# A change to a kernel

A Trainium2 kernel in raw Bass. Each change is traced through the code before it is run; then its result is given, and at the end why.

## The inputs

From the reference program:

~~~python
D_MODEL = 1024
BATCH = 1
SEQ = 1024
DEPTH = 1
GRID_W = 64
WIN_R = 8
WIN_C = 16
NA_HEADS = 8
NA_HEAD_DIM = D_MODEL // 16
NA_WIDTH = NA_HEADS * NA_HEAD_DIM
GLA_HEADS = 4
GLA_DK = D_MODEL // 16
GLA_DV = D_MODEL // 8
GLA_KEY_WIDTH = GLA_HEADS * GLA_DK
GLA_VAL_WIDTH = GLA_HEADS * GLA_DV
GLA_RANK = 16
GLA_TAU = 16.0
HGRN_HEADS = 4
HGRN_DK = 128
HGRN_DV = D_MODEL // 8
HGRN_KEY_WIDTH = HGRN_HEADS * HGRN_DK
HGRN_VAL_WIDTH = HGRN_HEADS * HGRN_DV
CHUNK = 16
N_BRANCHES = 3
PROJ_SIZES = (NA_WIDTH, NA_WIDTH, NA_WIDTH,
              GLA_KEY_WIDTH, GLA_KEY_WIDTH, GLA_VAL_WIDTH, GLA_VAL_WIDTH, 2 * GLA_RANK,
              HGRN_KEY_WIDTH, 2 * HGRN_KEY_WIDTH, HGRN_VAL_WIDTH, HGRN_VAL_WIDTH,
              N_BRANCHES * D_MODEL)
PROJ_WIDTH = sum(PROJ_SIZES)
FFN_HIDDEN = ((8 * D_MODEL // 3 + 255) // 256) * 256
N_MOD = 6
RMS_EPS = 1e-6
NEG_INF = -1e30
F_FLOOR = 1e-30
kernel_name = 'hybrid_na_gla_hgrn2_encoder'
_drawn_inputs = setup_inputs
def setup_inputs(seed: int = 0) -> dict:
    key = jax.random.key(seed)
    ks = jax.random.split(key, 24)
    nrm = lambda k, shape, scale: jax.random.normal(k, shape, jnp.float32) * scale
    return {
        'x': nrm(ks[0], (BATCH, SEQ, D_MODEL), 1.0),
        'c': nrm(ks[1], (BATCH, D_MODEL), 1.0),
        'w_ada': nrm(ks[2], (DEPTH, D_MODEL, N_MOD * D_MODEL), D_MODEL ** -0.5),
        'b_ada': nrm(ks[3], (DEPTH, N_MOD * D_MODEL), 0.02),
        'norm1_w': 1.0 + nrm(ks[4], (DEPTH, D_MODEL), 0.02),
        'w_in': nrm(ks[5], (DEPTH, D_MODEL, PROJ_WIDTH), D_MODEL ** -0.5),
        'na_rpb': nrm(ks[6], (DEPTH, NA_HEADS, 2 * WIN_R - 1, 2 * WIN_C - 1), 0.1),
        'gla_lr_up': nrm(ks[7], (DEPTH, 2, GLA_RANK, GLA_KEY_WIDTH), GLA_RANK ** -0.5),
        'gla_lr_bias': nrm(ks[8], (DEPTH, 2, GLA_KEY_WIDTH), 0.02),
        'gla_norm_w': 1.0 + nrm(ks[9], (DEPTH, GLA_DV), 0.02),
        'hgrn_lb_logits': nrm(ks[10], (DEPTH, 2 * HGRN_KEY_WIDTH), 1.0),
        'hgrn_norm_w': 1.0 + nrm(ks[11], (DEPTH, HGRN_DV), 0.02),
        'w_proj_na': nrm(ks[12], (DEPTH, NA_WIDTH, D_MODEL), NA_WIDTH ** -0.5),
        'w_proj_gla': nrm(ks[13], (DEPTH, GLA_VAL_WIDTH, D_MODEL), GLA_VAL_WIDTH ** -0.5),
        'w_proj_hgrn': nrm(ks[14], (DEPTH, HGRN_VAL_WIDTH, D_MODEL), HGRN_VAL_WIDTH ** -0.5),
        'w_out': nrm(ks[15], (DEPTH, D_MODEL, D_MODEL), D_MODEL ** -0.5),
        'norm2_w': 1.0 + nrm(ks[16], (DEPTH, D_MODEL), 0.02),
        'w_ffn_gate': nrm(ks[17], (DEPTH, D_MODEL, FFN_HIDDEN), D_MODEL ** -0.5),
        'w_ffn_up': nrm(ks[18], (DEPTH, D_MODEL, FFN_HIDDEN), D_MODEL ** -0.5),
        'w_ffn_down': nrm(ks[19], (DEPTH, FFN_HIDDEN, D_MODEL), FFN_HIDDEN ** -0.5),
        'final_norm_w': 1.0 + nrm(ks[20], (D_MODEL,), 0.02),
    }
def setup_inputs(seed=0):
    import zlib
    import numpy as np
    out = dict(_drawn_inputs(seed))
    spreads = {}
    factors = {'norm1_w': 4.489,
     'na_rpb': 79.175,
     'gla_lr_bias': 22.076,
     'gla_norm_w': 25.45,
     'hgrn_norm_w': 26.31,
     'norm2_w': 17.354,
     'final_norm_w': 24.605}
    for name, (base, spread) in spreads.items():
        noise = np.random.default_rng([zlib.crc32(name.encode()), seed]).standard_normal(out[name].shape)
        drawn = base * np.exp(spread * noise) if base else spread * noise
        out[name] = __import__('jax').numpy.asarray(drawn.astype(out[name].dtype))
    for name, factor in factors.items():
        out[name] = (out[name] * factor).astype(out[name].dtype)
    return out
~~~

## The kernel

This version passes the check below. Parts that the changes do not touch are left out, as marked.

~~~python
import concourse.bass as bass
from concourse import mybir
from contextlib import ExitStack
F32 = mybir.dt.float32
F32R = mybir.dt.float32r
U8 = mybir.dt.uint8
ACT = mybir.ActivationFunctionType
ALU = mybir.AluOpType
P = 128
D_MODEL = 1024
T = 1024
KD = 8
HALF = 512
NC = 8
LEVELS = [64, 32, 16, 8, 4, 2, 1]
NQ = 2 * len(LEVELS)
NADA = 16
EPS = 1e-6
F_FLOOR = 1e-30
LN_SPLIT = 2.0 ** -50
KF = 11
# ... lines 22 to 40 stand in the diff
    "diff_ready": (0, dict(hgrn_in=2, hgrn=NQ + 2, hgrn_last=NQ, gla=2 + NQ)),
    "exp_ready": (0, dict(hgrn=2 + NQ, gla=2 + NQ)),
    "ksum_ready": (0, dict(hgrn=1)),
    "kdec_ready": (0, dict(hgrn=2, gla=2)),
# ... lines 45 to 51 left out
    "acc_ready": (0, dict(out=2, dn1=2)),
    "sum_done": (0, dict(n2=1, fin=1)),
    "rstd_ready": (0, dict(pre=1, n2=1, fin=1)),
    "norm_ready": (0, dict(pre=8, n2=8, fin=8)),
# ... lines 56 to 78 stand in the diff
    "y_st1": (0, dict(out=1, dn0=1)),
    "out_st": (0, dict(fin=8)),
}
# ... lines 82 to 87 stand in the diff
    for name, (first, per) in PLAN.items():
        n, base[name] = first, {}
        for st in TRIPS:
            base[name][st] = n
            n += TRIPS[st] * per.get(st, 0)
    ctx = ExitStack()
    with ctx:
        sems = {k: ctx.enter_context(nc.semaphore(k)) for k in PLAN if k != "tile"}
        sem = lambda name: ctx.enter_context(nc.semaphore(name))
# ... lines 97 to 108 left out
        pool_step, dve_step = sem("pool_step"), sem("dve_step")
        lr_ld = sem("lr_ld")
        cmask_ld = sem("cmask_ld")
        class Pass:
            def __init__(self, e, stage, i=0):
                self.e, self.st, self.i, self.n = e, stage, i, {}
            def at(self, name, n):
                return base[name][self.st] + PLAN[name][1].get(self.st, 0) * self.i + n
            def up(self, name):
                self.n[name] = self.n.get(name, 0) + 1
                return sems[name]
            def wait(self, name, n):
                v = self.at(name, n)
                if isinstance(v, int) and v <= 0:
                    return
                self.e.wait_ge(sems[name], v)
            def wait_dma(self, name, n):
                v = self.at(name, n) * 16
                if isinstance(v, int) and v <= 0:
                    return
                self.e.wait_ge(sems[name], v)
            def tile(self, j):
                return self.at("tile", j)
            def tile_half(self, j):
                b, k = base["tile"][self.st], TILES[self.st]
                return b // 2 + (k // 2) * self.i + j // 2
            def wait_evac(self, j):
                self.e.wait_ge(tile_free[j % 2], self.tile_half(j) + 1)
            def wait_tile(self, j):
                self.e.wait_ge(tile_done, self.tile(j) + 1)
            def free_tile(self, ins, j):
                ins.then_inc(tile_free[j % 2], 1)
                self.wait_evac(j)
            def own(self, ins, name):
                ins.then_inc(self.up(name), 1)
                self.e.wait_ge(sems[name], self.at(name, self.n[name]))
            def free(self, ins, name, use):
                ins.then_inc(sems[name], 1)
                self.e.wait_ge(sems[name], self.at(name, use + 1))
            def end(self):
                for k, v in self.n.items():
                    TALLY[(k, self.st)] = v
# ... lines 151 to 154 left out
        def at(name, offset, shape, dt=F32):
# ... lines 156 to 162 left out
        WR = sb("WR", [P, 2, 2, KF, P], F32R)
        RAW = sb("RAW", [P, 2, KF, P])
        hs_at = place[0]
        HS = sb("HS", [P, 16, T], F32R)
# ... lines 167 to 169 left out
        BIG = at("BIG", z_at, [P, 24, T], F32R)
        px_at = z_at + 22 * T * 4
        PX = at("PX", px_at, [P, 2, NC, P + 1])
        CB = at("CB", px_at + 2 * NC * (P + 1) * 4, [P, T])
        LR = at("LR", px_at + (2 * NC * (P + 1) + T) * 4, [32, T])
        sb("rest_of_LR", [P, 16])
        PRM = sb("PRM", [P, NPRM])
        MOD = sb("MOD", [P, 48])
        SCL = sb("SCL", [P, 2, KD])
        MT = sb("MT", [P, 8])
# ... lines 180 to 182 left out
        CM = sb("CM", [P, 2, P])
        LUP = sb("LUP", [32, 2, P])
        AN = sb("AN", [P, 2, NC])
        SM = sb("SM", [P, 16])
        MASKF = at("MASKF", hs_at + 10 * T * 4, [P, len(LEVELS), P])
        ONES, IDENT = CM[:, 0, :], CM[:, 1, :]
        zt = lambda k: ZT[:, k, :]
        PD = [ctx.enter_context(nc.psum_tensor(f"PD{j}", [P, T], F32)) for j in range(2)]
        PG = ctx.enter_context(nc.psum_tensor("PG", [P, T], F32))
        PM = ctx.enter_context(nc.psum_tensor("PM", [P, T], F32))
        gates_dr = nc.dram_tensor("gates_scratch", [24, P, T], F32).ap()
        o_dr = nc.dram_tensor("o_scratch", [12, P, T], F32).ap()
        y_dr = nc.dram_tensor("y_scratch", [8, P, T], F32).ap()
        lr_dr = nc.dram_tensor("lr_scratch", [32, T], F32).ap()
        bias_dr = nc.dram_tensor("bias_scratch", [8, P, 14 * 64], F32).ap()
        Q, K0, K1, F0, F1, V, G = range(7)
        XB = [7, 8, 9, 10]
        A0, VT0, KT0, KT1, QD0, QD1, S0, S1, GB = 11, 12, 13, 14, 15, 16, 17, 18, 19
        LNX = KT1
        QRAW = KT0
        gV = [K1, V]
        gG = [G, 19]
# ... lines 205 to 208 left out
        def px_view(d, s):
            lo = 1 - d
            nb = P // (2 * s)
            v = PX[:, d, :, lo:lo + P].rearrange("p c (b t) -> p c b t", t=2 * s)
            r = PX[:, d, :, s:s + 2 * s * (nb - 1) + 1:2 * s] if nb > 1 else PX[:, d, :, s:s + 1]
            r = r.rearrange("p c (b o) -> p c b o", o=1).to_broadcast([P, NC, nb, 2 * s])
            return v, r
        def px_last(d):
            return PX[:, d, :, P:P + 1].to_broadcast([P, NC, P])
        NQT, NK, NV, NVT, NGB, NW = 0, 1, 2, 3, 11, 14
        NS = at("NS", z_at + 4 * T * 4, [P, 3, 5 * P])
        NPT = at("NPT", z_at + 6 * T * 4, [P, 2, 5 * P])
        NTR = at("NTR", z_at + 7424 * 4, [P, 2, 14 * 64])
        NTI = at("NTI", z_at + 9216 * 4, [P, 2, 5 * P])
        NCM = at("NCM", z_at + 10496 * 4, [P, 64 + 5 * P])
        def na_step(k):
            t = k % 8
            us = range(0, 4) if t < 2 else range(4, 8) if t > 5 else range(t - 2, t + 3)
            return k // 8, t, list(us)
# ... lines 228 to 230 left out
        def _(sp):
            sp.dma_start(PRM[:, :], prm).then_inc(const_ld, 16)
            sp.dma_start(CM[:, :, :], cmat).then_inc(const_ld, 16)
            sp.dma_start(MASKF[:, :, :], masks).then_inc(const_ld, 16)
            sp.dma_start(CB[:, :], cvec.to_broadcast([P, T])).then_inc(const_ld, 16)
            for k in range(4):
                sp.dma_start(ZT[:, 4 * k:4 * k + 4, :], w_ada[:, 4 * k:4 * k + 4, :]).then_inc(ada_pre[k], 16)
                if k == 0:
                    sp.dma_start(ZT[:, 16:24, :], xt).then_inc(x_ld, 16)
                    sp.dma_start(RAW[:, 1, 0:KD, :], w_lr).then_inc(w_raw[1], 16)
            def load(c, j, src):
# ... lines 242 to 259 stand in the diff
                    c = Pass(sp, st, i)
                    for j in range(per):
                        load(c, j, src[bass.ds(i * per + j, 1)])
        @block.gpsimd
        def _(pool):
            pool.sem_inc(w_raw[0], 16)
# ... lines 266 to 270 left out
            def split(slot, kt, n, half, inc):
                pool.wait_ge(w_raw[slot], 16 * (half + 1))
                if not (isinstance(n, int) and n - 1 <= 0):
                    pool.wait_ge(tile_done, n - 1)
                pool.sem_inc(pool_step, 1)
                raw, hi, lo = RAW[:, slot, 0:kt, :], WR[:, slot, 0, 0:kt, :], WR[:, slot, 1, 0:kt, :]
                pool.tensor_copy(hi, raw).then_inc(w_hi, inc)
# ... lines 278 to 284 stand in the diff
                    for j in range(2):
                        split(j, kt, i * 2 + (b + j), i + b // 2, 1)
        @block.tensor
        def _(pe):
            def dense(c, j, kt, mov, lo_at, each=None):
                pe.wait_ge(w_ready, c.tile(j) + 1)
                pe.wait_ge(tile_free[j % 2], c.tile_half(j))
                s = j % 2
                for k in range(kt):
                    if each is not None:
                        Pass(pe, each[0]).wait("lo_ready", each[1] + k + 1)
                    for n, (w, x) in enumerate(((0, 0), (0, lo_at), (1, 0))):
                        for h in range(2):
                            last = pe.matmul(PD[s][:, h * HALF:(h + 1) * HALF], WR[:, s, w, k, :],
                                             mov[:, k + x, h * HALF:(h + 1) * HALF],
                                             start=(k == 0 and n == 0), stop=(k == kt - 1 and n == 2))
                last.then_inc(tile_done, 1)
            def sum_squares(c, src):
                for ct in range(KD):
                    c.wait("sq_ready", ct + 1)
                    for h in range(2):
                        last = pe.matmul(PG[:, h * HALF:(h + 1) * HALF], ONES, src(ct)[:, h * HALF:(h + 1) * HALF],
                                         start=(ct == 0), stop=(ct == KD - 1))
                    last.then_inc(c.up("sq_used"), 1)
            def total(c, acc):
                for h in range(2):
                    last = pe.matmul(PG[:, h * HALF:(h + 1) * HALF], ONES, acc[:, h * HALF:(h + 1) * HALF],
                                     start=True, stop=True)
                last.then_inc(c.up("sum_done"), 1)
# ... lines 314 to 317 left out
            for k in range(KD):
                c.wait("lo_ready", k + 1)
                for n, (w, x) in enumerate(((0, 0), (0, KD), (1, 0))):
                    for h in range(2):
                        last = pe.matmul(PD[1][:, h * HALF:(h + 1) * HALF], WR[:, 1, w, k, :],
# ... lines 323 to 326 left out
            def turn(c, src, use):
                c.wait("misc_free", use)
                for n in range(NC):
                    last = pe.transpose(PM[:, n * P:(n + 1) * P], src[:, n * P:(n + 1) * P], IDENT)
                last.then_inc(c.up("misc_done"), 1)
# ... lines 332 to 350 left out
            def states(c, use, d, heads):
                c.wait("misc_free", use)
                KT = zt(KT0 + d)
# ... lines 354 to 358 left out
            def outputs(c, use, rows, vt, a):
                c.wait("misc_free", use)
                for n in range(NC):
# ... lines 362 to 367 left out
                    for m, (l, r) in enumerate(terms):
                        last = pe.matmul(PM[:, cols], l, r, start=(m == 0), stop=(m == len(terms) - 1))
                last.then_inc(c.up("misc_done"), 1)
            def head_sums(c, use, nth, sq):
                c.wait("osq_ready", nth + 1)
                for h in range(2):
                    c.wait(f"gram_free{h}", use)
                    pe.matmul(PG[:, h * HALF:(h + 1) * HALF], ONES, zt(sq)[:, h * HALF:(h + 1) * HALF],
                              start=True, stop=True).then_inc(c.up("gram_done"), 1)
# ... lines 377 to 381 left out
            def hgrn_head(c):
# ... lines 383 to 389 left out
                c.wait("misc_free", 3)
# ... lines 391 to 400 left out
                outputs(c, 5, ALL, VT0, A0)
                head_sums(c, 8, 0, A0)
                c.end()
            with pe.Fori(0, TRIPS["hgrn"]) as i:
# ... lines 405 to 412 stand in the diff
                    c.wait("misc_free", d)
                    for h in range(2):
# ... lines 415 to 426 stand in the diff
                c.wait("misc_free", 6)
                for d in range(2):
                    states(c, 6 + d, d, list(zip(ROWS, gVT)))
                    gram(c, d, zt(K0), zt(Q), ROWS[d])
                for l in range(len(LEVELS)):
# ... lines 432 to 483 stand in the diff
                for j in range(6):
                    dense(c, j, 4, BIG[:, 8 * (j % 3):8 * (j % 3) + 8, :], 4, ("mid", 4 * (j % 3)))
            with pe.Fori(0, TRIPS["out"]) as i:
                c = Pass(pe, "out", i)
# ... lines 488 to 507 left out
        def _(act):
            act.sem_inc(sems["gram_free0"], 1)
            act.sem_inc(sems["gram_free1"], 1)
            act.sem_inc(sems["misc_free"], 1)
            act.sem_inc(sems["mod_ready"], 1)
            for m in range(3):
                act.sem_inc(sems[f"gate_st{m}"], 16)
            act.sem_inc(sems["o_st"], 16)
            act.sem_inc(tile_free[0], 1)
# ... lines 517 to 536 left out
                c.own(A(HS[:, ct, :], zt(16 + ct), ACT.Identity, bias=MOD[:, ct:ct + 1], scale=SCL[:, 0, ct:ct + 1]), "hi_ready")
            act.wait_ge(tile_done, 2)
            c.own(A(zt(0)[0:32, :], PD[1][0:32, :], ACT.Copy), "act_own")
            act.sem_inc(tile_free[1], 1)
# ... lines 541 to 547 stand in the diff
            def decays(c, d):
                c.wait("diff_ready", EARLY[c.st] + d + 1)
                x, lo = zt(XB[d]), 1 - d
# ... lines 551 to 554 left out
            def level_exp(c, q):
                s = LEVELS[q // 2]
                c.wait("diff_ready", EARLY[c.st] + 2 + q + 1)
# ... lines 558 to 560 left out
            def store_gate(c, j, m, row, gb):
                c.wait_tile(j)
                c.wait_dma(f"gate_st{m}", c.n.get(f"gate_st{m}", 0))
                c.free_tile(A(zt(gb), PD[j % 2][:, :], ACT.Sigmoid), j)
                act.dma_start(gates_dr[bass.ds(row, 1)].rearrange("n p t -> (n p) t"), zt(gb)
                              ).then_inc(c.up(f"gate_st{m}"), 16)
            def head_out(c, use, nth, ob, sq, rb, gu):
                c.wait("misc_done", use + 1)
# ... lines 569 to 572 left out
                act.sem_inc(sems["gram_free0"], 1)
                act.sem_inc(sems["gram_free1"], 1)
                c.own(A(zt(rb), zt(rb), ACT.Exp, scale=-0.5), "orstd_ready")
            def store_o(c, nth, row, ob):
                c.wait("o_ready", nth + 1)
                act.dma_start(o_dr[bass.ds(row, 1)].rearrange("n p t -> (n p) t"), zt(ob)).then_inc(c.up("o_st"), 16)
            def raw_tile(c, j, dst):
                c.wait_tile(j)
                c.free_tile(A(zt(dst), PD[j % 2][:, :], ACT.Copy), j)
# ... lines 582 to 603 left out
            def decay_tile(c, j, d):
# ... lines 605 to 607 left out
                act.sem_inc(c.up("f_ready"), 1)
# ... lines 609 to 612 left out
            def fill_head(c, j):
                if j < 4:
                    store_gate(c, j, j - 1, c.i * 3 + (j - 1), GB + j - 1)
                elif j < 6:
                    if j == 5:
                        decay_ln(c, 0)
                    c.wait_dma(f"gate_st{j - 4}", 1)
# ... lines 620 to 630 left out
            c.end()
            with act.Fori(0, TRIPS["hgrn"]) as i:
                hgrn_head(Pass(act, "hgrn", i), i, fill_head)
# ... lines 634 to 652 stand in the diff
                    c.own(A(x, x, ACT.Exp, scale=-1.0), "act_own")
# ... lines 654 to 666 stand in the diff
                for hh in range(2):
                    for h in range(2):
                        c.wait("gram_done", 2 * hh + h + 1)
                        c.free(A(zt(gA[hh])[:, h * HALF:(h + 1) * HALF], PG[:, h * HALF:(h + 1) * HALF], ACT.Copy, scale=2.0),
# ... lines 671 to 719 stand in the diff
            for n in range(12):
                if n % 4 == 0:
                    act.wait_ge(o_ld[n // 4], 16)
                c.own(A(BIG[:, 8 * (n // 4) + n % 4, :], H2[:, n, :], ACT.Copy), "hi_ready")
            c.end()
            with act.Fori(0, TRIPS["merge"]) as i:
                c = Pass(act, "merge", i)
                for j in range(6):
                    act.wait_ge(tile_free[j % 2], c.tile_half(j))
                    act.dma_start(zt(24 + j % 2), gates_dr[bass.ds(i * 6 + j, 1)].rearrange("n p t -> (n p) t")
                                  ).then_inc(c.up(f"in_ld{j % 2}"), 16)
# ... lines 731 to 736 left out
            with act.Fori(0, TRIPS["out"]) as i:
                c = Pass(act, "out", i)
                for j in range(2):
                    act.wait_ge(tile_free[j], c.tile_half(j))
                    act.dma_start(zt(24 + j), xt[:, bass.ds(i * 2 + j, 1), :].rearrange("p n t -> p (n t)")
                                  ).then_inc(c.up(f"in_ld{j}"), 16)
                for j in range(2):
                    x1 = ZT[:, bass.ds(i * 2 + (16 + j), 1), :].rearrange("p n t -> p (n t)")
                    c.wait_evac(j)
                    act.dma_start(y_dr[bass.ds(i * 2 + j, 1)].rearrange("n p t -> (n p) t"), x1
                                  ).then_inc(c.up(f"y_st{j}"), 16)
# ... lines 748 to 801 left out
        def _(dve):
# ... lines 803 to 875 left out
            def carry(c, use, d):
                c.wait("misc_done", use + 1)
                S = chunked(zt(S0 + d))
                ps = chunked(PM[:, :])
                order = list(range(0, 7)) if d == 0 else list(range(7, 0, -1))
                for m, n in enumerate(order):
                    to = S[:, n + 1 if d == 0 else n - 1, :]
                    if m == 0:
                        ins = dve.tensor_copy(to, ps[:, n, :])
                    else:
                        ins = stt(to, S[:, n, :], AN[:, d, n:n + 1], ps[:, n, :], ALU.mult, ALU.add)
                    if m == len(order) - 1:
                        c.free(ins, "misc_free", use)
                    else:
                        c.own(ins, "dve_own")
# ... lines 891 to 907 left out
            def hgrn_head(c, i, last):
# ... lines 909 to 918 left out
                for q in range(NQ):
                    level_products(c, q, K0, K1)
                    if q == 0:
                        carry(c, 4, 1)
                        c.wait("gram_free0", 1)
                        c.wait("gram_free1", 1)
# ... lines 925 to 951 left out
            cumulate(c, 0)
            cumulate(c, 1)
            c.end()
# ... lines 955 to 962 stand in the diff
                    f, x = zt(F0 + d), zt(XB[d])
                    c.own(stt(x, f, -1.0, f, ALU.mult, ALU.max), "ln_in")
                for d in range(2):
                    c.wait("ln_out", d + 1)
                    f = zt(F0 + d)
# ... lines 968 to 987 stand in the diff
                        if q >= 2:
                            c.wait("gram_done", 4 * (q // 2 + 1))
# ... lines 990 to 1037 stand in the diff
                at = 8 * (n // 4) + n % 4
                c.wait("hi_ready", n + 1)
                c.own(tt(BIG[:, at + 4, :], H2[:, n, :], BIG[:, at, :].bitcast(F32), ALU.subtract), "lo_ready")
            c.end()
# ... lines 1042 to 1112 left out
def kernel(**inputs):
# ... lines 1114 to 1125 left out
    w_ada = a["w_ada"][0].T.reshape(48, P, D_MODEL).transpose(1, 0, 2)
    w = a["w_in"][0]
    w_lr = np.concatenate([w[:, 3072:3104], np.zeros((D_MODEL, P - 32), w.dtype)], axis=1)
    w_lr = pieces(w_lr)[0]
    order = []
    gate = [5664 + (2 - g % 3) * D_MODEL + (g // 3) * P for g in range(24)]
    head = [[3616 + P * h, 4128 + P * h, 3104 + P * h, 4640 + P * h] for h in range(4)]
# ... lines 1133 to 1143 stand in the diff
    w_out = pieces(a["w_out"][0])
    wg, wu, wd = pieces(a["w_ffn_gate"][0]), pieces(a["w_ffn_up"][0]), pieces(a["w_ffn_down"][0])
    w_up = np.stack([wg, wu], axis=1).reshape(2, 2 * KF, P, KD, P)
    w_dn = np.stack([wd[:, :, 0:KF], wd[:, :, KF:2 * KF]])
    lup = np.zeros((2, 32, 2, P), w.dtype)
# ... lines 1149 to 1180 left out
~~~

## The check

Each version is built for the chip and then run in the instruction-level simulator with its race detector on. The run must end, and the outputs must be finite and agree with the reference within bounds. A version can fail by a data race, a semaphore race, a deadlock, NaN or inf, wrong values, a read of memory that it has not written, or a refusal by the build. The simulator fills memory that was never written with NaN and refuses most reads of bytes that still belong to an earlier tile.

## Change 1, to the kernel above

~~~diff
--- before.py
+++ after.py
@@ -22,19 +22,20 @@
 NEG_INF = -1e30
 PC_C, PC_BADA, PC_N1, PC_N2, PC_NF, PC_GN, PC_HN, PC_LB, PC_ZB = 0, 8, 56, 64, 72, 80, 81, 82, 90
 NPRM = 94
-TRIPS = dict(pre=1, hgrn_in=1, hgrn=3, hgrn_last=1, gla=2, na=4, mid=1, merge=4, mid2=1, out=4, n2=1, up0=11, dn0=4, up1=11, dn1=4, fin=1)
-TILES = dict(pre=2, hgrn_in=4, hgrn=8, hgrn_last=8, gla=8, na=4, merge=6, out=2, up0=2, dn0=2, up1=2, dn1=2)
+TRIPS = dict(pre=1, hgrn_in=1, hgrn=3, hgrn_last=1, gla0=1, gla1=1, na=2, mid=1, merge=4, mid2=1, out=4, n2=1, up0=11, dn0=4, up1=11, dn1=4, fin=1)
+TILES = dict(pre=2, hgrn_in=4, hgrn=8, hgrn_last=8, gla0=10, gla1=10, na=6, merge=6, out=2, up0=2, dn0=2, up1=2, dn1=2)
 PLAN = {
     "tile": (0, TILES),
     "gram_done": (0, dict(hgrn=18, gla=36)),
-    "gram_free0": (1, dict(hgrn=9, gla=18, na=1)),
+    "gram_free0": (1, dict(hgrn=9, gla=18, na=2)),
     "gram_free1": (1, dict(hgrn=9, gla=18)),
-    "misc_done": (0, dict(hgrn=6, gla=10, na=1)),
-    "misc_free": (1, dict(hgrn=6, gla=10, na=1)),
+    "misc_done": (0, dict(hgrn=6, gla=10, na=2)),
+    "misc_free": (1, dict(hgrn=6, gla=10, na=2)),
     "dve_own": (0, dict(pre=37, hgrn_in=26, hgrn=56, hgrn_last=30, gla=50, na=27, merge=2, mid2=1, n2=10)),
     "act_own": (0, dict(pre=4, hgrn_in=4, hgrn=23, hgrn_last=19, gla=22, n2=1, fin=1)),
     "param_ready": (0, dict(pre=1)),
     "sig_ready": (0, dict(hgrn=2, gla=2)),
+    "qk_ready": (0, dict(gla1=2)),
     "f_ready": (0, dict(hgrn_in=2, hgrn=2, hgrn_last=0)),
     "ln_in": (0, dict(hgrn_in=2, hgrn=2, hgrn_last=0, gla=2)),
     "ln_out": (0, dict(hgrn_in=2, hgrn=2, hgrn_last=0, gla=2)),
@@ -56,23 +57,23 @@
     "hi_ready": (0, dict(pre=8, mid=12, mid2=8, n2=8, up0=1, up1=1)),
     "lo_ready": (0, dict(pre=8, mid=12, mid2=8, n2=8, up0=1, up1=1)),
     "merged": (0, dict(merge=2)),
-    "s_done": (0, dict(na=16)),
-    "s_read": (0, dict(na=16)),
-    "pv_done": (0, dict(na=1)),
-    "max_ready": (0, dict(na=16)),
-    "p_exp": (0, dict(na=16)),
-    "p_norm": (0, dict(na=16)),
-    "pt_done": (0, dict(na=16)),
-    "pt_ready": (0, dict(na=16)),
-    "ada_ld0": (0, dict(na=1)),
-    "ada_ld1": (0, dict(na=1)),
-    "mod_ready": (1, dict(na=1)),
+    "s_done": (0, dict(na=32)),
+    "s_read": (0, dict(na=32)),
+    "pv_done": (0, dict(na=2)),
+    "max_ready": (0, dict(na=32)),
+    "p_exp": (0, dict(na=32)),
+    "p_norm": (0, dict(na=32)),
+    "pt_done": (0, dict(na=32)),
+    "pt_ready": (0, dict(na=32)),
+    "ada_ld0": (0, dict(na=2)),
+    "ada_ld1": (0, dict(na=2)),
+    "mod_ready": (1, dict(na=2)),
     "lup_ld": (0, dict(gla=1)),
-    "bias_ld": (0, dict(na=1)),
-    "o_st": (1, dict(hgrn=1, gla=2, na=1)),
-    "gate_st0": (1, dict(hgrn=1, hgrn_last=3, gla=1, na=1)),
-    "gate_st1": (1, dict(hgrn=1, hgrn_last=2, gla=1)),
-    "gate_st2": (1, dict(hgrn=1, hgrn_last=2)),
+    "bias_ld": (0, dict(na=2)),
+    "o_st": (1, dict(hgrn=1, gla=2, na=2)),
+    "gate_st0": (1, dict(hgrn=1, hgrn_last=3, gla0=1, gla1=2)),
+    "gate_st1": (1, dict(hgrn=1, hgrn_last=2, gla0=1, gla1=2)),
+    "gate_st2": (1, dict(hgrn=1, hgrn_last=2, gla1=2)),
     "in_ld0": (0, dict(merge=3, out=1, dn0=1, dn1=1)),
     "in_ld1": (0, dict(merge=3, out=1, dn0=1, dn1=1)),
     "y_st0": (0, dict(out=1, dn0=1)),
@@ -82,6 +83,8 @@
 for _, per in PLAN.values():
     if "hgrn" in per:
         per.setdefault("hgrn_last", per["hgrn"])
+    if "gla" in per:
+        per["gla0"] = per["gla1"] = per.pop("gla")
 TALLY = {}
 def trunk(nc, cvec, prm, masks, cmat, cmask, xt, w_ada, w_lr, w_in, w_proj, w_out, w_up, w_dn, lup, rpb, out):
     base = {}
@@ -242,18 +245,18 @@
                 sp.wait_ge(w_ready, c.tile(j) - 1)
                 sp.dma_start(RAW[:, j % 2, 0:src.shape[2], :], src.rearrange("n p k m -> p (n k) m")
                              ).then_inc(w_raw[j % 2], 16)
-            for st in ("hgrn_in", "hgrn", "hgrn_last", "gla", "na"):
+            for st in ("hgrn_in", "hgrn", "hgrn_last", "gla0", "gla1", "na"):
                 per, first = TILES[st], base["tile"][st] - TILES["pre"]
                 with sp.Fori(0, TRIPS[st]) as i:
                     c = Pass(sp, st, i)
                     for j in range(per):
                         load(c, j, w_in[bass.ds(i * per + (first + j), 1)])
-                        if st == "na" and j == 3:
-                            c.wait("mod_ready", 0)
+                        if st == "na" and j % 3 == 2:
+                            c.wait("mod_ready", j // 3)
                             c.wait_evac(0)
                             for a in range(2):
                                 sp.dma_start(ZT[:, NW + 4 * a:NW + 4 * a + 4, :],
-                                             w_ada[:, bass.ds(i * 8 + (NADA + 4 * a), 4), :]).then_inc(sems[f"ada_ld{a}"], 16)
+                                             w_ada[:, bass.ds(i * 16 + (NADA + 8 * (j // 3) + 4 * a), 4), :]).then_inc(sems[f"ada_ld{a}"], 16)
             for st, src, per in (("merge", w_proj, 6), ("out", w_out, 2), ("up0", w_up[0], 2), ("dn0", w_dn[0], 2),
                                  ("up1", w_up[1], 2), ("dn1", w_dn[1], 2)):
                 with sp.Fori(0, TRIPS[st]) as i:
@@ -278,7 +281,7 @@
                 pool.wait_ge(w_hi, n + 1)
                 pool.tensor_tensor(lo, raw, hi.bitcast(F32), ALU.subtract).then_inc(w_ready, inc)
             split(1, KD, 1, 0, 2)
-            for st, kt in (("hgrn_in", 8), ("hgrn", 8), ("hgrn_last", 8), ("gla", 8), ("na", 8), ("merge", 4), ("out", 8), ("up0", 8), ("dn0", KF),
+            for st, kt in (("hgrn_in", 8), ("hgrn", 8), ("hgrn_last", 8), ("gla0", 8), ("gla1", 8), ("na", 8), ("merge", 4), ("out", 8), ("up0", 8), ("dn0", KF),
                            ("up1", 8), ("dn1", KF)):
                 with pool.Fori(0, TRIPS[st] * TILES[st] // 2) as i:
                     b = base["tile"][st]
@@ -405,8 +408,7 @@
                 hgrn_head(Pass(pe, "hgrn", i))
             hgrn_head(Pass(pe, "hgrn_last"))
             ROWS = [slice(0, 64), slice(64, 128)]
-            with pe.Fori(0, TRIPS["gla"]) as i:
-                c = Pass(pe, "gla", i)
+            def gla_pair(c, first, fills):
                 c.wait_dma("lup_ld", 1)
                 pe.wait_ge(lr_ld, 16)
                 for d in range(2):
@@ -415,12 +417,12 @@
                         last = pe.matmul(PM[:, h * HALF:(h + 1) * HALF], LUP[:, d, :], LR[:, h * HALF:(h + 1) * HALF],
                                          start=True, stop=True)
                     last.then_inc(c.up("misc_done"), 1)
-                for j in range(4):
+                for j in range(first + 2):
                     dense(c, j, KD, HS, KD)
                 for hh in range(2):
-                    c.wait_evac(2 + hh)
+                    c.wait_evac(first + hh)
                     turn(c, zt(gV[hh]), 2 + hh)
-                dense(c, 4, KD, HS, KD)
+                dense(c, first + 2, KD, HS, KD)
                 for d in range(2):
                     c.wait("kdec_ready", d + 1)
                     turn(c, zt(F0 + d), 4 + d)
@@ -432,52 +434,54 @@
                     c.wait("x_ready", 2 * l + 2)
                     for hh in range(2):
                         level(c, 2 + 2 * l + hh, l, ROWS[hh])
-                    if l in (1, 3, 5):
-                        dense(c, 5 + l // 2, KD, HS, KD)
+                    if l < fills:
+                        dense(c, first + 3 + l, KD, HS, KD)
                 for hh in range(2):
                     c.wait("attn_ready", hh + 1)
                     outputs(c, 8 + hh, ROWS[hh], gVT[hh], gA[hh])
                     head_sums(c, 16 + hh, hh, XB[2 + hh])
                 c.end()
+            gla_pair(Pass(pe, "gla0"), 2, 5)
+            gla_pair(Pass(pe, "gla1"), 0, 7)
             with pe.Fori(0, TRIPS["na"]) as i:
                 c = Pass(pe, "na", i)
-                for j in range(3):
-                    dense(c, j, KD, HS, KD)
-                c.wait_evac(2)
-                turn(c, zt(NV), 0)
-                dense(c, 3, KD, HS, KD)
-                c.wait("misc_free", 1)
-                c.wait_evac(2)
-                c.wait_evac(3)
-                c.wait("gram_free0", 0)
-                c.wait("gram_free1", 0)
-                for k in range(19):
-                    if k < 16:
-                        if k >= 2:
-                            c.wait("s_read", k - 1)
-                        head, t, us = na_step(k)
-                        rows, n = ROWS[head], len(us) * P
-                        for lo in range(0, n, HALF):
-                            hi = min(n, lo + HALF)
-                            last = pe.matmul(PD[k % 2][:, lo:hi], zt(NQT)[rows, t * P:(t + 1) * P],
-                                             zt(NK)[rows, us[0] * P + lo:us[0] * P + hi], start=True, stop=True)
-                        last.then_inc(c.up("s_done"), 1)
-                    if 2 <= k <= 17:
-                        c.wait("p_norm", k - 1)
+                for u in range(2):
+                    for j in range(3 * u, 3 * u + 3):
+                        dense(c, j, KD, HS, KD)
+                    c.wait_evac(3 * u + 2)
+                    turn(c, zt(NV), u)
+                    c.wait("misc_free", u + 1)
+                    c.wait_evac(3 * u + 1)
+                    c.wait("gram_free0", u)
+                    if u == 0:
+                        c.wait("gram_free1", 0)
+                    for k in range(19):
+                        if k < 16:
+                            if k >= 2:
+                                c.wait("s_read", 16 * u + k - 1)
+                            head, t, us = na_step(k)
+                            rows, n = ROWS[head], len(us) * P
+                            for lo in range(0, n, HALF):
+                                hi = min(n, lo + HALF)
+                                last = pe.matmul(PD[k % 2][:, lo:hi], zt(NQT)[rows, t * P:(t + 1) * P],
+                                                 zt(NK)[rows, us[0] * P + lo:us[0] * P + hi], start=True, stop=True)
+                            last.then_inc(c.up("s_done"), 1)
+                        if 2 <= k <= 17:
+                            c.wait("p_norm", 16 * u + k - 1)
+                            if k >= 3:
+                                c.wait("pt_ready", 16 * u + k - 2)
+                            for m in range(len(na_step(k - 2)[2])):
+                                last = pe.transpose(PM[:, m * P:(m + 1) * P], NS[:, (k - 2) % 3, m * P:(m + 1) * P], IDENT)
+                            last.then_inc(c.up("pt_done"), 1)
                         if k >= 3:
-                            c.wait("pt_ready", k - 2)
-                        for m in range(len(na_step(k - 2)[2])):
-                            last = pe.transpose(PM[:, m * P:(m + 1) * P], NS[:, (k - 2) % 3, m * P:(m + 1) * P], IDENT)
-                        last.then_inc(c.up("pt_done"), 1)
-                    if k >= 3:
-                        c.wait("pt_ready", k - 2)
-                        head, t, us = na_step(k - 3)
-                        rows = ROWS[head]
-                        for m, u in enumerate(us):
-                            last = pe.matmul(PG[rows, t * P:(t + 1) * P], zt(NVT)[:, u * P + rows.start:u * P + rows.stop],
-                                             NPT[:, (k - 3) % 2, m * P:(m + 1) * P],
-                                             start=(m == 0), stop=(m == len(us) - 1))
-                last.then_inc(c.up("pv_done"), 1)
+                            c.wait("pt_ready", 16 * u + k - 2)
+                            head, t, us = na_step(k - 3)
+                            rows = ROWS[head]
+                            for m, u in enumerate(us):
+                                last = pe.matmul(PG[rows, t * P:(t + 1) * P], zt(NVT)[:, u * P + rows.start:u * P + rows.stop],
+                                                 NPT[:, (k - 3) % 2, m * P:(m + 1) * P],
+                                                 start=(m == 0), stop=(m == len(us) - 1))
+                    last.then_inc(c.up("pv_done"), 1)
                 c.end()
             with pe.Fori(0, TRIPS["merge"]) as i:
                 c = Pass(pe, "merge", i)
@@ -541,7 +545,7 @@
             act.dma_start(lr_dr, zt(0)[0:32, :]).then_inc(lr_st, 16)
             act.wait_ge(lr_st, 16)
             c.end()
-            EARLY = dict(hgrn=-2, hgrn_last=-2, gla=0)
+            EARLY = dict(hgrn=-2, hgrn_last=-2, gla0=0, gla1=0)
             def evac_turned(c, dst, use, nth):
                 c.wait("misc_done", nth)
                 c.free(A(dst, PM[:, :], ACT.Copy), "misc_free", use)
@@ -634,19 +638,21 @@
             hgrn_head(Pass(act, "hgrn_last"), 3, lambda c, j: store_gate(c, j, (j - 1) % 3, 9 + (j - 1), GB + (j - 1) % 3))
             act.dma_start(LR[:, :], lr_dr).then_inc(lr_ld, 16)
             for m in range(3):
-                Pass(act, "gla").wait_dma(f"gate_st{m}", 0)
-            Pass(act, "gla").wait_dma("o_st", 0)
-            with act.Fori(0, TRIPS["gla"]) as i:
-                c = Pass(act, "gla", i)
-                act.dma_start(LUP[:, :, :], lup[bass.ds(i, 1)].rearrange("n r d m -> (n r) d m")
+                Pass(act, "gla0").wait_dma(f"gate_st{m}", 0)
+            Pass(act, "gla0").wait_dma("o_st", 0)
+            def gla_pair(c, i, first, fill):
+                act.dma_start(LUP[:, :, :], lup[i]
                               ).then_inc(c.up("lup_ld"), 16)
                 for d in range(2):
                     c.wait("misc_done", d + 1)
-                    c.free(A(zt(F0 + d), PM[:, :], ACT.Identity, bias=PRM[:, bass.ds(i + (PC_ZB + 2 * d), 1)]), "misc_free", d)
-                c.wait_tile(0)
-                c.free_tile(A(zt(Q), PD[0][:, :], ACT.Copy, scale=0.125), 0)
-                c.wait_tile(1)
-                c.free_tile(A(zt(K0), PD[1][:, :], ACT.Copy), 1)
+                    c.free(A(zt(F0 + d), PM[:, :], ACT.Identity, bias=PRM[:, i + PC_ZB + 2 * d:i + PC_ZB + 2 * d + 1]), "misc_free", d)
+                if i == 0:
+                    c.wait_tile(0)
+                    c.free_tile(A(zt(Q), PD[0][:, :], ACT.Copy, scale=0.125), 0)
+                    raw_tile(c, 1, K0)
+                else:
+                    c.own(A(zt(Q), zt(QRAW), ACT.Copy, scale=0.125), "qk_ready")
+                    c.own(A(zt(K0), zt(V), ACT.Copy), "qk_ready")
                 for d in range(2):
                     c.wait("ln_in", d + 1)
                     x = zt(XB[d])
@@ -654,13 +660,12 @@
                     c.own(A(x, x, ACT.Ln, bias=EP[:, 1:2]), "ln_out")
                 for hh in range(2):
                     c.wait_dma(f"gate_st{hh}", 0)
-                    c.wait_tile(2 + hh)
-                    c.free_tile(A(zt(gV[hh]), PD[hh][:, :], ACT.Copy), 2 + hh)
+                    raw_tile(c, first + hh, gV[hh])
                 for hh in range(2):
                     evac_turned(c, zt(gVT[hh]), 2 + hh, 3 + hh)
                 for d in range(2):
                     decays(c, d)
-                c.wait_tile(4)
+                c.wait_tile(first + 2)
                 c.own(A(zt(gG[0]), PD[0][:, :], ACT.Sigmoid), "sig_ready")
                 for d in range(2):
                     evac_turned(c, zt(KT0 + d), 4 + d, 5 + d)
@@ -671,49 +676,53 @@
                                f"gram_free{h}", hh)
                 for q in range(NQ):
                     level_exp(c, q)
-                    if q == 6:
-                        c.wait_tile(5)
+                    if q == 5:
+                        c.wait_tile(first + 3)
                         c.own(A(zt(gG[1]), PD[1][:, :], ACT.Sigmoid), "sig_ready")
-                    if q == 10:
-                        store_gate(c, 6, 0, i * 2 + 16, gV[0])
-                store_gate(c, 7, 1, i * 2 + 17, gV[1])
+                    elif q > 5 and q % 2:
+                        fill(c, first + 3 + (q - 5) // 2)
+                for j in range(first + 8, TILES[c.st]):
+                    fill(c, j)
                 for hh in range(2):
                     head_out(c, 8 + hh, hh, F0 + hh, XB[2 + hh], XB[hh], 16 + hh)
-                    store_o(c, hh, i * 2 + (4 + hh), F0 + hh)
+                    store_o(c, hh, i * 2 + 4 + hh, F0 + hh)
                 c.wait_dma("o_st", 2)
                 c.end()
-            for m in range(2):
+            def fill_pair(c, j):
+                if j < 8:
+                    store_gate(c, j, j - 6, 16 + (j - 6), (K1, KT1)[j - 6])
+                else:
+                    raw_tile(c, j, (QRAW, V)[j - 8])
+            gla_pair(Pass(act, "gla0"), 0, 2, fill_pair)
+            gla_pair(Pass(act, "gla1"), 1, 0, lambda c, j: store_gate(c, j, (j - 4) % 3, 18 + (j - 4), (K1, KT1, KT0)[(j - 4) % 3]))
+            for m in range(3):
                 Pass(act, "na").wait_dma(f"gate_st{m}", 0)
             act.wait_ge(rpb_st, 16 * 16)
             act.dma_start(NCM[:, :], cmask).then_inc(cmask_ld, 16)
             with act.Fori(0, TRIPS["na"]) as i:
                 c = Pass(act, "na", i)
-                act.dma_start(NTR[:, :, :], bias_dr[bass.ds(i * 2, 2)].rearrange("e p x -> p e x")).then_inc(c.up("bias_ld"), 16)
-                c.wait_tile(0)
-                c.free_tile(A(zt(NQT), PD[0][:, :], ACT.Copy, scale=0.125), 0)
-                c.wait_tile(1)
-                c.free_tile(A(zt(NK), PD[1][:, :], ACT.Copy), 1)
-                c.wait_tile(2)
-                c.free_tile(A(zt(NV), PD[0][:, :], ACT.Copy), 2)
-                evac_turned(c, zt(NVT), 0, 1)
-                store_gate(c, 3, 0, i + 20, NGB)
-                for k in range(18):
-                    if k < 16:
-                        n = len(na_step(k)[2]) * P
-                        c.wait("max_ready", k + 1)
-                        p = NS[:, k % 3, 0:n]
-                        c.own(A(p, p, ACT.Exp, bias=SM[:, 4 + k % 2:5 + k % 2], accum_out=SM[:, 8 + k % 2:9 + k % 2]), "p_exp")
-                    if k >= 2:
-                        n = len(na_step(k - 2)[2]) * P
-                        c.wait("pt_done", k - 1)
-                        c.own(A(NPT[:, (k - 2) % 2, 0:n], PM[:, 0:n], ACT.Copy), "pt_ready")
-                c.wait("pv_done", 1)
-                c.free(A(zt(NV), PG[:, :], ACT.Copy), "gram_free0", 0)
-                act.dma_start(o_dr[bass.ds(i + 8, 1)].rearrange("n p t -> (n p) t"), zt(NV)).then_inc(c.up("o_st"), 16)
-                c.wait_dma("o_st", 1)
-                c.end()
-            for m in range(3):
-                Pass(act, "mid").wait_dma(f"gate_st{m}", 0)
+                for u in range(2):
+                    act.dma_start(NTR[:, :, :], bias_dr[bass.ds(i * 4 + 2 * u, 2)].rearrange("e p x -> p e x")).then_inc(c.up("bias_ld"), 16)
+                    c.wait_tile(3 * u)
+                    c.free_tile(A(zt(NQT), PD[u][:, :], ACT.Copy, scale=0.125), 3 * u)
+                    raw_tile(c, 3 * u + 1, NK)
+                    raw_tile(c, 3 * u + 2, NV)
+                    evac_turned(c, zt(NVT), u, u + 1)
+                    for k in range(18):
+                        if k < 16:
+                            n = len(na_step(k)[2]) * P
+                            c.wait("max_ready", 16 * u + k + 1)
+                            p = NS[:, k % 3, 0:n]
+                            c.own(A(p, p, ACT.Exp, bias=SM[:, 4 + k % 2:5 + k % 2], accum_out=SM[:, 8 + k % 2:9 + k % 2]), "p_exp")
+                        if k >= 2:
+                            n = len(na_step(k - 2)[2]) * P
+                            c.wait("pt_done", 16 * u + k - 1)
+                            c.own(A(NPT[:, (k - 2) % 2, 0:n], PM[:, 0:n], ACT.Copy), "pt_ready")
+                    c.wait("pv_done", u + 1)
+                    c.free(A(zt(NV), PG[:, :], ACT.Copy), "gram_free0", u)
+                    act.dma_start(o_dr[bass.ds(i * 2 + (8 + u), 1)].rearrange("n p t -> (n p) t"), zt(NV)).then_inc(c.up("o_st"), 16)
+                    c.wait_dma("o_st", u + 1)
+                c.end()
             c = Pass(act, "mid")
             for b in range(3):
                 act.dma_start(H2[:, 4 * b:4 * b + 4, :], o_dr[4 * b:4 * b + 4].rearrange("n p t -> p n t")).then_inc(o_ld[b], 16)
@@ -955,8 +964,7 @@
             with dve.Fori(0, TRIPS["hgrn"]) as i:
                 hgrn_head(Pass(dve, "hgrn", i), i, False)
             hgrn_head(Pass(dve, "hgrn_last"), 3, True)
-            with dve.Fori(0, TRIPS["gla"]) as i:
-                c = Pass(dve, "gla", i)
+            def gla_pair(c, first):
                 own = lambda ins: c.own(ins, "dve_own")
                 for d in range(2):
                     c.wait("misc_free", d + 1)
@@ -968,20 +976,24 @@
                     own(stt(f, f, 0.0, zt(XB[d]), ALU.min, ALU.subtract))
                     own(ts(f, f, 1.0 / 16.0, None, ALU.mult))
                     cumulate(c, d)
-                c.wait_evac(0)
-                c.wait_evac(1)
+                if first:
+                    c.wait_evac(0)
+                    c.wait_evac(1)
+                else:
+                    c.wait("qk_ready", 2)
                 decayed(c, K0, K0)
                 c.wait("sig_ready", 1)
-                c.free_tile(tt(zt(gG[0]), zt(gG[0]), PD[0][:, :], ALU.mult), 4)
+                c.free_tile(tt(zt(gG[0]), zt(gG[0]), PD[0][:, :], ALU.mult), first + 2)
                 level_diff(c, 0)
                 level_diff(c, 1)
                 carry(c, 6, 0)
-                carry(c, 7, 1)
-                c.wait("gram_free0", 2)
-                c.wait("gram_free1", 2)
                 for q in range(NQ + 2):
                     if q < NQ:
                         level_products(c, q, K0, K0)
+                    if q == 0:
+                        carry(c, 7, 1)
+                        c.wait("gram_free0", 2)
+                        c.wait("gram_free1", 2)
                     if q >= 2 and q % 2 == 0:
                         level_select(c, q // 2 - 1, gA[0], q)
                     if q + 2 < NQ:
@@ -990,48 +1002,51 @@
                         level_diff(c, q + 2)
                     if q >= 2 and q % 2:
                         level_select(c, q // 2 - 1, gA[1], q)
-                    if q == 7:
+                    if q == 5:
                         c.wait("sig_ready", 2)
-                        c.free_tile(tt(zt(gG[1]), zt(gG[1]), PD[1][:, :], ALU.mult), 5)
+                        c.free_tile(tt(zt(gG[1]), zt(gG[1]), PD[1][:, :], ALU.mult), first + 3)
                 for hh in range(2):
                     c.own(dve.memset(SM[:, 15:16], 0.0), "attn_ready")
                 for hh in range(2):
                     finish_head(c, hh, F0 + hh, XB[hh], gG[hh], PC_GN)
                 c.end()
+            gla_pair(Pass(dve, "gla0"), 2)
+            gla_pair(Pass(dve, "gla1"), 0)
             dve.wait_ge(cmask_ld, 16)
             with dve.Fori(0, TRIPS["na"]) as i:
                 c = Pass(dve, "na", i)
                 own = lambda ins: c.own(ins, "dve_own")
-                c.wait_dma("bias_ld", 1)
-                tr = NTR[:, :, :].rearrange("p e (r k) -> p (e r) k", k=64)
-                cm = NCM[:, 0:64].rearrange("p (o k) -> p o k", o=1).to_broadcast([P, 28, 64])
-                own(tt(tr, tr, cm, ALU.add))
-                for e in range(2):
-                    own(tt(NTI[:, e, :], NTR[:, e, P:6 * P], NCM[:, 64:64 + 5 * P], ALU.add))
-                for k in range(17):
-                    if k < 16:
-                        head, t, us = na_step(k)
-                        n = len(us) * P
-                        at = (us[0] - t + 3) * P
-                        bias = NTI[:, head, 0:n] if len(us) == 5 else NTR[:, head, at:at + n]
-                        c.wait("s_done", k + 1)
-                        dve.sem_inc(dve_step, 1)
-                        c.own(dve.tensor_tensor_reduce(NS[:, k % 3, 0:n], PD[k % 2][:, 0:n], bias, 1.0, -3.0e38, ALU.add,
-                                                       ALU.max, SM[:, k % 2:k % 2 + 1]), "s_read")
-                        c.own(ts(SM[:, 4 + k % 2:5 + k % 2], SM[:, k % 2:k % 2 + 1], -1.0, None, ALU.mult), "max_ready")
-                    if k >= 1:
-                        m, p = (k - 1) % 2, NS[:, (k - 1) % 3, 0:len(na_step(k - 1)[2]) * P]
-                        c.wait("p_exp", k)
-                        own(dve.reciprocal(SM[:, 12 + m:13 + m], SM[:, 8 + m:9 + m]))
-                        c.own(ts(p, p, SM[:, 12 + m:13 + m], None, ALU.mult), "p_norm")
-                    if 8 <= k < 16:
-                        t = k - 8
-                        if t % 4 == 0:
-                            c.wait_dma(f"ada_ld{t // 4}", 1)
+                for u in range(2):
+                    c.wait_dma("bias_ld", u + 1)
+                    tr = NTR[:, :, :].rearrange("p e (r k) -> p (e r) k", k=64)
+                    cm = NCM[:, 0:64].rearrange("p (o k) -> p o k", o=1).to_broadcast([P, 28, 64])
+                    own(tt(tr, tr, cm, ALU.add))
+                    for e in range(2):
+                        own(tt(NTI[:, e, :], NTR[:, e, P:6 * P], NCM[:, 64:64 + 5 * P], ALU.add))
+                    for k in range(17):
+                        if k < 16:
+                            head, t, us = na_step(k)
+                            n = len(us) * P
+                            at = (us[0] - t + 3) * P
+                            bias = NTI[:, head, 0:n] if len(us) == 5 else NTR[:, head, at:at + n]
+                            c.wait("s_done", 16 * u + k + 1)
                             dve.sem_inc(dve_step, 1)
-                        own(dve.tensor_tensor_reduce(zt(NW + t), zt(NW + t), CB[:, :], 1.0, 0.0, ALU.mult, ALU.add, MT[:, t:t + 1]))
-                c.own(tt(MOD[:, bass.ds(i * 8 + NADA, 8)], MT[:, :], PRM[:, bass.ds(i * 8 + (PC_BADA + NADA), 8)], ALU.add),
-                      "mod_ready")
+                            c.own(dve.tensor_tensor_reduce(NS[:, k % 3, 0:n], PD[k % 2][:, 0:n], bias, 1.0, -3.0e38, ALU.add,
+                                                           ALU.max, SM[:, k % 2:k % 2 + 1]), "s_read")
+                            c.own(ts(SM[:, 4 + k % 2:5 + k % 2], SM[:, k % 2:k % 2 + 1], -1.0, None, ALU.mult), "max_ready")
+                        if k >= 1:
+                            m, p = (k - 1) % 2, NS[:, (k - 1) % 3, 0:len(na_step(k - 1)[2]) * P]
+                            c.wait("p_exp", 16 * u + k)
+                            own(dve.reciprocal(SM[:, 12 + m:13 + m], SM[:, 8 + m:9 + m]))
+                            c.own(ts(p, p, SM[:, 12 + m:13 + m], None, ALU.mult), "p_norm")
+                        if 8 <= k < 16:
+                            t = k - 8
+                            if t % 4 == 0:
+                                c.wait_dma(f"ada_ld{t // 4}", u + 1)
+                                dve.sem_inc(dve_step, 1)
+                            own(dve.tensor_tensor_reduce(zt(NW + t), zt(NW + t), CB[:, :], 1.0, 0.0, ALU.mult, ALU.add, MT[:, t:t + 1]))
+                    c.own(tt(MOD[:, bass.ds(i * 16 + (NADA + 8 * u), 8)], MT[:, :], PRM[:, bass.ds(i * 16 + (PC_BADA + NADA + 8 * u), 8)], ALU.add),
+                          "mod_ready")
                 c.end()
             c = Pass(dve, "mid")
             for n in range(12):
@@ -1133,11 +1148,11 @@
     order += head[0]
     for h in range(4):
         order += [5152 + P * h] + (gate[3 * h:3 * h + 3] + head[h + 1] if h < 3 else gate[9:16])
-    for p in range(2):
-        order += [1536 + P * p, 1792 + P * p, 2048 + 2 * P * p, 2048 + 2 * P * p + P, 2560 + 2 * P * p, 2560 + 2 * P * p + P]
-        order += gate[16 + 2 * p:18 + 2 * p]
+    gla = [[1536 + P * p, 1792 + P * p] + [2048 + 2 * P * p, 2048 + 2 * P * p + P, 2560 + 2 * P * p, 2560 + 2 * P * p + P]
+           for p in range(2)]
+    order += gla[0] + gate[16:18] + gla[1][0:2] + gla[1][2:] + gate[18:24]
     for p in range(4):
-        order += [P * p, 512 + P * p, 1024 + P * p] + [gate[20 + p]]
+        order += [P * p, 512 + P * p, 1024 + P * p]
     w_in = pieces(np.concatenate([w[:, o:o + P] for o in order], axis=1))
     pr = [pieces(a[f"w_proj_{b}"][0]) for b in ("hgrn", "gla", "na")]
     w_proj = np.stack([pr[n % 3][n // 3] for n in range(24)])
~~~

### Trace

1. The hunks in order.
   - TRIPS, TILES and PLAN: `gla` becomes `gla0` and `gla1` of 10 tiles each, `na` goes to 2 trips of 6 tiles, and the per-trip `na` counts double. `qk_ready` is new and the `gate_st` counts are redistributed.
   - PLAN loop: each `gla` entry is copied to `gla0` and `gla1`.
   - sp: stage list, and the `ada` loads at j = 2 and 5.
   - pool: stage list.
   - pe: `gla_pair(c, first, fills)`, and `na` as a loop `for u in range(2)`.
   - act: `EARLY`, `gla_pair`, `fill_pair`, gate stores into K1, KT1 and KT0, and `na` with `u`. The gate wait moves from `mid` to `na`.
   - dve: `gla_pair` with `carry(c, 7, 1)` moved, and `na` with `u`.
   - host: tile order.

2. Tile count and order. Before, 2*8 + 4*4 = 32 tiles; after, 10 + 10 + 2*6 = 32. The host list gives gla0 `gla[0]` (6), gates 16 and 17, then Q and K of pair 1. gla1 gets V, V, G, G and gates 18 to 23, and `na` gets 4*3. The base of `na` is 2+4+24+8+10+10 = 58, which is even, so `tile_half` starts at 29 and grows by 3 per trip. This agrees with three tiles per parity in a trip.

3. Does each gla tile have one producer and one evacuation, in a workable order? With first = 2, PE issues tiles 0 to 3, then 4, then 5 to 9 after levels 0 to 4. ACT takes tile 5 at q = 5, then `first + 3 + (q - 5) // 2` gives 6, 7, 8, 9 at q = 7, 9, 11, 13. With first = 0, PE issues 3 to 9 after levels 0 to 6; ACT takes 3 at q = 5, 4 to 7 inside the loop, and 8 and 9 after it. Middle case: tile 7 of gla0 follows level 2 and needs tile 5 freed, which DVE does at the end of q = 5. Level 2 needs the products of q = 4 and 5, and ACT issues `level_exp(c, 5)` before its wait for tile 5, which follows level 0. No cycle appears.

4. Gate counters. gla0 stores m = 0 and 1 once each. In gla1, `(j - 4) % 3` for j = 4 to 9 gives two each. PLAN says 1, 1 and 2, 2, 2, so they match. Rows 16, 17 and 18 to 23 cover the host's gates.

5. Do the moved gate buffers overwrite live data? KT1 and KT0 are read by `states` on PE. ACT writes them only after a `wait_tile` for a dense that PE issues after `states`; the Trainium skill's TensorE page says matmuls complete in program order, so that tile's count covers the earlier read. K1 and V were transposed before `evac_turned` passed. Lines 205 to 208, which define `gVT` and `gA`, are left out; nothing printed puts KT0 or KT1 there.

6. Carrying Q and K across pairs. gla0 writes QRAW and V with `raw_tile`; gla1 copies them with `c.own(..., "qk_ready")`, twice, as planned, and DVE waits `qk_ready` 2 before `decayed`. The old Q and K0 have their last readers before `attn_ready`, and ACT's `head_out` waits `misc_done`, which follows it. V is refilled by `raw_tile` only after the `own` wait on the copy out of it. K1 is protected by `wait_dma("gate_st0", 0)` and KT1 by the `gate_st1` wait. This closes.

7. `carry(c, 7, 1)` after the products of q = 0: PE's next use of PM is `outputs(c, 8, ...)`, which waits `misc_free` 8, so the later evacuation is still ordered. The level loop does not need it earlier.

8. sp in `na`: at j = 2 it waits `mod_ready` 0 and tile 0's evacuation, then loads NW. At j = 5 it waits `mod_ready` 1, after DVE's last use of NW for u = 0. Columns `16*i + 16 + 8*u + 4*a` end at 48. The tiles for u = 1 are already loaded when it blocks, so no cycle comes from here.

9. PSUM between halves, as intended: dense 3 writes PD[1], last read by DVE for k = 15. PE waits for the 16th `p_norm` at k = 17, and that increment follows this read. PM is covered by the 16th `pt_ready`. ACT's `PD[u]` matches tile 3u. These hold if `u` keeps its value through the half.

10. Does PE's `u` keep its value? The outer line is `for u in range(2):`. Inside its k loop stands
   `for m, u in enumerate(us):`
   with `zt(NVT)[:, u * P + rows.start:...]`. In the old code the outer name did not exist. In Python this inner loop rebinds the same variable. ACT and DVE contain no such inner loop, so their `u` stays 0 or 1.
   - Half u = 0, k = 0, 1: no `s_read` wait; s_done 1 and 2.
   - k = 2: `s_read` 16*0 + 1 = 1, `p_norm` 1. u is still 0.
   - k = 3: `s_read` 2, s_done 4, `p_norm` 2, `pt_ready` 1. Then `na_step(0)` has t = 0 and us = [0, 1, 2, 3], so u leaves as 3.
   - k = 4: `c.wait("s_read", 16 * u + k - 1)` becomes 16*3 + 3 = 51.
   The base of `s_read` is 0, because only `na` has it, and trip i = 0 adds 32*0. PE therefore waits for 51.

11. Can anything raise `s_read` to 51? Its only increment is DVE's `c.own(dve.tensor_tensor_reduce(...), "s_read")`, one per step. DVE has completed k = 0 to 3, so it stands at 4. At k = 4 DVE waits `s_done` 5, which PE issues only after its own wait. ACT waits `max_ready` 5 from DVE in turn. Even a whole first trip reaches only 32. PE and DVE wait on each other for ever. The loop is reached on every schedule, since u is a build-time value.

12. A later k would carry other values: us = [0, 1, 2, 3] at t = 1 and [0, 1, 2, 3, 4] at t = 2 leave u as 3 and 4. None of this is reached. The increment tallies stay correct, since `c.up` is called 32 times for `s_done` whatever u is, so a count of increments would not flag the wait values.

13. Weighing: the gla rearrangement closes at each place tested. The rebinding of `u` in PE's `na` loop is certain on every schedule and is met in the first half of the first trip, at k = 4. No earlier fault was found in the printed lines. The forecast is a hang, with PE held at `s_read` 51 while that semaphore stands at 4.

Verdict before the run: it deadlocks (chance of passing: 3 in 100).

### Result

The version deadlocked.

~~~text
DeadlockException: Deadlock detected!
simulate(): machine quiescent with 15 timeline(s) still parked — deadlock:
  Core 0: DVE waits for PE, PE waits for DVE.
  The program has branches, so an instruction said to be still to come may never run.
  Core 0: DVE is stuck at I-9716 (EventSemaphore, just before kernel.py:1034): s_done (Sem131) is 4 and must be >= 5. PE I-4631 (Matmult, kernel.py:466) adds 1 on each pass of its loop, and PE is stuck in that loop at I-4664; 31 more instructions would add to it.
  Core 0: PE is stuck at I-4664 (Matmult, kernel.py:466): s_read (Sem132) is 4 and must be >= 51. DVE I-11026 (ISA, kernel.py:1034) adds 1 on each pass of its loop, and DVE is stuck in that loop at I-9716; 31 more instructions would add to it.
  Core 0: ACT is stuck at I-7313 (Activation, kernel.py:716): max_ready (Sem134) is 4 and must be >= 5. DVE I-9666 (TensorScalarPtr, kernel.py:1036) adds 1 on each pass of its loop, and DVE is stuck in that loop at I-9716; 31 more instructions would add to it.
  Core 0: PL is stuck at I-783 (EventSemaphore, just before kernel.py:280): tile_done (Sem157) is 61 and must be >= 62. PE
~~~

## Trying a fix

Step 10 already found this fault: PE I-4664 waits for s_read 51, which is 16*3 + 3 at k = 4, while s_read is 4. DVE's s_done 4 and ACT's max_ready 4 follow; the PL entry is cut. The key-block loop variable needs its own name.

~~~diff
--- before.py
+++ after.py
@@ -478,6 +478,6 @@
                             head, t, us = na_step(k - 3)
                             rows = ROWS[head]
-                            for m, u in enumerate(us):
-                                last = pe.matmul(PG[rows, t * P:(t + 1) * P], zt(NVT)[:, u * P + rows.start:u * P + rows.stop],
+                            for m, blk in enumerate(us):
+                                last = pe.matmul(PG[rows, t * P:(t + 1) * P], zt(NVT)[:, blk * P + rows.start:blk * P + rows.stop],
                                                  NPT[:, (k - 3) % 2, m * P:(m + 1) * P],
                                                  start=(m == 0), stop=(m == len(us) - 1))
~~~

With `blk` as the block index, `u` stays 0 or 1 through each half, so the waits become 16 * u plus the step and s_read 3 suffices at k = 4. The matmul still reads the same NVT columns, and no count or space changes. The remaining risk is a race or wrong value in the second half, the second trip or the merge, which the hang hid. The printed PSUM, bias and `ada` handoffs between halves are ordered, so a pass is likely. Chance of passing: 90 in 100.

The patched version failed with a data race.

~~~text
RaceCondition: Single-core race (core 0)
READ(NTR_73) without proper synchronization with prior op WRITE(NTR_73) which is DVE instruction #951, but this READ is only synchronized with DVE instructions through #950.
Prior Instruction I-9652 : DVE TensorTensor wait:S[bias_ld]>=R[DVE_tmp_9649] out=[dt.float32@NTR_73_set:[[1792, 128], [1, 1792]]] in=[dt.float32@NTR_73_set:[[1792, 128], [1, 1792]], dt.float32@NCM_75_set:[[704, 128], [0, 28], [1, 64]]] op=AluOpType.add  update:S[dve_own]++1
Current Instruction I-9658 : DVE TensorTensor wait:S[dve_own]>=R[DVE_tmp_9655] out=[dt.float32@NTI_74_set:[[1280, 128], [1, 640]]] in=[dt.float32@NTR_73_set+128:[[1792, 128], [1, 640]], dt.float32@NCM_75_set+64:[[704, 128], [1, 640]]] op=AluOpType.add  update:S[dve_own]++1
~~~

### A second try, on top of the first

The first fault is gone: the hang at s_read no longer shows, and a second fault that it hid does. DVE I-9658 reads NTR, which DVE I-9652 (#951) wrote, yet its dve_own wait does not cover #951: the read is synchronized with DVE only through #950. In DVE's `na` loop each half calls `own` 3 times for NTR and NTI, 16 times for the reciprocals and 8 times for the `ada` reductions: 27. Change 1 put two halves in a trip, 54, but left `dve_own` at na=27. `at` adds that 27 per trip, so at i = 1 every dve_own wait asks for 27 less than the value its own instruction produces, and an older increment satisfies it. The trip is inferred; the message names none. The repair has to supply 54 in PLAN, which also corrects the base of merge, mid2 and n2. Every other `na` count used in the loop was already doubled.

~~~diff
--- before.py
+++ after.py
@@ -32,5 +32,5 @@
     "misc_done": (0, dict(hgrn=6, gla=10, na=2)),
     "misc_free": (1, dict(hgrn=6, gla=10, na=2)),
-    "dve_own": (0, dict(pre=37, hgrn_in=26, hgrn=56, hgrn_last=30, gla=50, na=27, merge=2, mid2=1, n2=10)),
+    "dve_own": (0, dict(pre=37, hgrn_in=26, hgrn=56, hgrn_last=30, gla=50, na=54, merge=2, mid2=1, n2=10)),
     "act_own": (0, dict(pre=4, hgrn_in=4, hgrn=23, hgrn_last=19, gla=22, n2=1, fin=1)),
     "param_ready": (0, dict(pre=1)),
~~~

With na=54, trip 1 starts its dve_own waits where trip 0 ended, so each wait counts the increment just before it, and merge starts from 2 * 54 past the base of `na`, the true total. If some count were too high, a wait would now hang instead of racing; 3 + 16 + 8 per half leaves no such excess. The remaining risk is a further fault in the second trip or a later stage, which looks small. Chance of passing: 92 in 100.

The patched version passed the check.

The run confirms both patches together; the first try's run had already shown the hang gone without the count. The patched version was not run on a chip. The patch cures both faults: each `dve_own` wait of trip 1 now counts the increment of its own instruction, and the key-block index no longer touches the half index. It gives up no overlap and no part of the change. The `dve_own` hunk was not run without the rename.

## Why change 1 failed

The rule for the first fault comes from Python as the code uses it: an inner loop that reuses a name rebinds it, and later `c.wait` calls build the wrong number into the program. Before the change PE's `na` body had no outer `u`, so `for m, u in enumerate(us):` could harm nothing. The wait is unsatisfiable in the program itself, so a chip would hang too (not run).

The rule for the second fault comes from `at`: a per-trip count in PLAN has to equal the increments that one trip makes. If it is too low, the waits of the next trip, and those of later stages on that semaphore, can be met by older increments; if it is too high, they can ask for a value that is never reached. Before the change one trip held one half, and the count of 27 was right. The first try's run showed this fault once the hang no longer hid it: the read of NTR was not ordered after the DVE write of it just before.

The trace in hindsight. Step 10 decided it, with step 11 showing that 51 is unreachable; the first message confirms both. Step 1 is false in "the per-trip `na` counts double": `dve_own` keeps `na=27` although a trip now makes 2 × (1 + 2 + 16 + 8) = 54 increments. The trace missed that second fault. Step 12's "The increment tallies stay correct" holds for `s_done`, with 32, but not for `dve_own`. Step 5 left `gVT` and `gA` to lines not printed. The runs got through both gla pairs without a report, and the patched version supports steps 3 to 7.

To carry over. When a body is wrapped in a new Python loop, look for inner loops that rebind its index, and recompute later wait values after the rebinding. Recount every per-trip semaphore total of that stage, including those the diff left unchanged.
